# A change to a kernel

A Trainium2 kernel in raw Bass. Each change is traced through the code before it is run; then its result is given, and at the end why.

## The inputs

From the reference program:

~~~python
D_MODEL = 1024
BATCH = 1
SEQ = 1024
DEPTH = 1
PLE_DIM = 256
N_HEADS = 16
N_KV_HEADS = 2
HEAD_DIM = 64
GROUP = N_HEADS // N_KV_HEADS
ATTN_WIDTH = N_HEADS * HEAD_DIM
KV_WIDTH = N_KV_HEADS * HEAD_DIM
CONV_WIDTH = D_MODEL
CONV_KERNEL = 31
WINDOW = 128
BLOCK = 128
ROPE_DIM = HEAD_DIM // 4
ROPE_THETA = 500000.0
N_BRANCH = 2
EPS = 1e-6
MAX_POS_OFFSET = 1024
COL_SIZES = (CONV_WIDTH, CONV_WIDTH, CONV_WIDTH,
             ATTN_WIDTH, KV_WIDTH, KV_WIDTH, ATTN_WIDTH,
             D_MODEL, D_MODEL)
IN_WIDTH = sum(COL_SIZES)
kernel_name = "hybrid_conformer_conv_swa_sink_gated_merge"
_drawn_inputs = setup_inputs
def setup_inputs(seed: int = 0) -> dict:
    key = jax.random.key(seed)
    ks = jax.random.split(key, 20)
    f32 = jnp.float32
    x = jax.random.normal(ks[0], (BATCH, SEQ, D_MODEL), f32)
    p = jax.random.normal(ks[1], (DEPTH, BATCH, SEQ, PLE_DIM), f32)
    offsets = jax.random.randint(ks[2], (BATCH, 1), 0, MAX_POS_OFFSET, dtype=jnp.int32)
    positions = offsets + jnp.arange(SEQ, dtype=jnp.int32)[None, :]
    w_in = jax.random.normal(ks[3], (DEPTH, D_MODEL, IN_WIDTH), f32) * D_MODEL ** -0.5
    ln_pre = 1.0 + 0.05 * jax.random.normal(ks[4], (DEPTH, D_MODEL), f32)
    ln_post = 1.0 + 0.05 * jax.random.normal(ks[5], (DEPTH, D_MODEL), f32)
    w_dw = jax.random.normal(ks[6], (DEPTH, CONV_KERNEL, CONV_WIDTH), f32) * CONV_KERNEL ** -0.5
    b_dw = 0.02 * jax.random.normal(ks[7], (DEPTH, CONV_WIDTH), f32)
    conv_ln_g = 1.0 + 0.05 * jax.random.normal(ks[8], (DEPTH, CONV_WIDTH), f32)
    conv_ln_b = 0.02 * jax.random.normal(ks[9], (DEPTH, CONV_WIDTH), f32)
    w_pw = jax.random.normal(ks[10], (DEPTH, CONV_WIDTH, CONV_WIDTH), f32) * CONV_WIDTH ** -0.5
    sinks = 0.5 * jax.random.normal(ks[11], (DEPTH, N_HEADS), f32)
    w_br_conv = jax.random.normal(ks[12], (DEPTH, CONV_WIDTH, D_MODEL), f32) * CONV_WIDTH ** -0.5
    w_br_attn = jax.random.normal(ks[13], (DEPTH, ATTN_WIDTH, D_MODEL), f32) * ATTN_WIDTH ** -0.5
    w_out = jax.random.normal(ks[14], (DEPTH, D_MODEL, D_MODEL), f32) * D_MODEL ** -0.5
    w_ple_gate = jax.random.normal(ks[15], (DEPTH, D_MODEL, D_MODEL), f32) * D_MODEL ** -0.5
    w_ple_proj = jax.random.normal(ks[16], (DEPTH, PLE_DIM, D_MODEL), f32) * PLE_DIM ** -0.5
    return {"x": x, "p": p, "positions": positions, "w_in": w_in, "ln_pre": ln_pre,
            "ln_post": ln_post, "w_dw": w_dw, "b_dw": b_dw, "conv_ln_g": conv_ln_g,
            "conv_ln_b": conv_ln_b, "w_pw": w_pw, "sinks": sinks, "w_br_conv": w_br_conv,
            "w_br_attn": w_br_attn, "w_out": w_out, "w_ple_gate": w_ple_gate,
            "w_ple_proj": w_ple_proj}
def setup_inputs(seed=0):
    import zlib
    import numpy as np
    out = dict(_drawn_inputs(seed))
    spreads = {}
    factors = {'conv_ln_b': 4.323, 'sinks': 8.0}
    for name, (base, spread) in spreads.items():
        noise = np.random.default_rng([zlib.crc32(name.encode()), seed]).standard_normal(out[name].shape)
        drawn = base * np.exp(spread * noise) if base else spread * noise
        out[name] = __import__('jax').numpy.asarray(drawn.astype(out[name].dtype))
    for name, factor in factors.items():
        out[name] = (out[name] * factor).astype(out[name].dtype)
    return out
~~~

## The kernel

This version passes the check below. Parts that the changes do not touch are left out, as marked.

~~~python
from contextlib import ExitStack
import concourse.bass as bass
from concourse import mybir
F32 = mybir.dt.float32
F32R = mybir.dt.float32r
I32 = mybir.dt.int32
U32 = mybir.dt.uint32
ALU = mybir.AluOpType
ACT = mybir.ActivationFunctionType
AX_X = mybir.AxisListType.X
P = 128
D = 1024
S = 1024
KT = D // P
HALF = 512
PLE_KT = 2
TAPS = 31
PAD = TAPS - 1
# ... lines 19 to 24 stand in the diff
LAST_PARTS = (slice(0, 128), slice(128, 512), slice(512, 768), slice(768, 1024))
NEG = -3.0e38
MAGIC = 12582912.0
TWO_PI = (6.28125, 0.0019350051879882812, 3.0199159819567e-07)
A0 = 0
K_TILE, V_TILE = 32, 33
Q0 = 34
C0 = 42
D0 = 50
# ... lines 34 to 49 left out
def build(nc, dram):
    with ExitStack() as ctx:
        def sem(name):
            return ctx.enter_context(nc.semaphore(name))
        KB = 1024
        start = (nc.sbuf_base + 31) // 32 * 32
        RA, RB, RC, RD, RE = (start + 32 * KB * j for j in range(5))
        W = start + 160 * KB
        G = W + 24 * KB
        def at(name, shape, dt, offset):
            return nc.alloc_sbuf_tensor_at(name, [P] + shape, dt, offset=offset)
# ... lines 61 to 64 left out
        qo = at("qo", [KT, S], F32, RD)
# ... lines 66 to 68 left out
        p_lo = at("p_lo", [PLE_KT, S], F32R, RD + 16 * KB)
        u_size = (4 * (PAD + S) + 31) // 32 * 32
        u = [at(f"u{j}", [PAD + S], F32, RD + 32 * KB - u_size * (2 - j)) for j in range(2)]
        wp_raw = at("wp_raw", [PLE_STEPS, KT * P], F32, RE)
        wp_hi = at("wp_hi", [PLE_STEPS, KT * P], F32R, RE + 8 * KB)
        wp_lo = at("wp_lo", [PLE_STEPS, KT * P], F32R, RE + 16 * KB)
        kdup = at("kdup", [2, S], F32, RE)
        vmix = at("vmix", [NB, P], F32, RE + 8 * KB)
        cos_t = at("cos_t", [S], F32, RE + 12 * KB)
        sin_t = at("sin_t", [S], F32, RE + 16 * KB)
        rtmp = at("rtmp", [S], F32, RE + 20 * KB)
        v_t = at("v_t", [S], F32, RE + 24 * KB)
        k_raw = at("k_raw", [S], F32, RE + 28 * KB)
        probs = [at(f"probs{g}", [HEADS // 2, P], F32, RE + KB * (24, 28)[g]) for g in range(2)]
# ... lines 83 to 88 stand in the diff
        merged = at("merged", [KT, S], F32, RA)
        c_hi = at("c_hi", [KT, S], F32R, RB)
        c_lo = at("c_lo", [KT, S], F32R, RC)
        y_hi = at("y_hi", [KT, S], F32R, RE)
# ... lines 93 to 96 left out
        x1_hi = at("x1_hi", [KT, S], F32R, RE)
# ... lines 98 to 101 left out
        w_hi = at("w_hi", [2, KT * P], F32R, W + 8 * KB)
        w_lo = at("w_lo", [2, KT * P], F32R, W + 16 * KB)
        tanh_t = at("tanh_t", [S], F32, G)
# ... lines 105 to 107 left out
        ring = at("ring", [2, S], F32, G + 4 * KB)
# ... lines 109 to 111 left out
        ident = at("ident", [P], F32, G + 20 * KB)
# ... lines 113 to 127 left out
        psg = ctx.enter_context(nc.psum_tensor("psg", [P, 2, S], F32))
        psb = ctx.enter_context(nc.psum_tensor("psb", [P, 4, HALF], F32))
# ... lines 130 to 145 left out
        ps_free = [sem("ps_free0"), sem("ps_free1")]
# ... lines 147 to 149 left out
        tanh_ready = sem("tanh_ready")
# ... lines 151 to 170 left out
        conv_done = sem("conv_done")
        csum_done = sem("csum_done")
        x_again = [sem(f"x_again{n}") for n in range(4)]
        ple_loaded = sem("ple_loaded")
# ... lines 175 to 180 stand in the diff
        unpacked = [sem(f"unpacked{n}") for n in range(2)]
        last_roped = sem("last_roped")
        rope_done = sem("rope_done")
        k_dup = sem("k_dup")
# ... lines 185 to 192 left out
        turned = sem("turned")
        pt_masked = sem("pt_masked")
        pt_copied = sem("pt_copied")
        pv_done = sem("pv_done")
        o_ready = sem("o_ready")
# ... lines 198 to 201 left out
        stored = sem("stored")
        XT, XR, PT, WALL, COLS, CONST, POS, SINKS, OUT = (dram[n] for n in (
            "xT", "x_rows", "pT", "weights", "cols", "masks", "positions", "sinks_b", "outT"))
        GATES, PLE = dram["gates"], dram["ple"]
# ... lines 206 to 213 stand in the diff
            return cols[:, k + COL[name]:k + COL[name] + 1]
        class Chain:
            def __init__(self, eng, s):
                self.eng, self.s, self.base, self.n = eng, s, 0, 0
            def step(self, ins):
# ... lines 219 to 222 left out
            def enter(self, i, per, first=0):
                self.before, self.per = self.base + self.n, per
                self.base, self.n = (i - first) * per + self.before, 0
# ... lines 226 to 232 left out
        def ple_freed(t):
            slot = ple_slot(t)
# ... lines 235 to 244 left out
        def _(sp):
            def load_weights(step, slot, need=None):
                if need is not None:
                    sp.wait_ge(w_lo_ready, need)
                sp.dma_start(w_raw[:, slot, :], WALL[:, step, :]).then_inc(w_loaded[slot], 16)
# ... lines 250 to 253 left out
            sp.dma_start(p_raw[:, 0, 0:HALF], PT[:, 0, 0:HALF]).then_inc(p_loaded[0], 16)
            sp.dma_start(p_raw[:, 0, HALF:], PT[:, 0, HALF:]).then_inc(p_loaded[1], 16)
            sp.dma_start(wp_raw[:, 0, FIRST:], WALL[:, 0, FIRST:]).then_inc(wp_loaded[0], 16)
            sp.dma_start(p_raw[:, 1, :], PT[:, 1, :]).then_inc(p_loaded[2], 16)
            for c in range(NB):
                if c == 2:
                    sp.dma_start(wp_raw[:, 1, :], WALL[:, 1, :]).then_inc(wp_loaded[1], 16)
                if c == 4:
                    sp.dma_start(ident[:], CONST[:, 0, :]).then_inc(ident_loaded, 16)
# ... lines 263 to 280 left out
            def pack(j):
                n, c = pack_of(j)
                sp.wait_ge(ps_free[j % 2], (Q0 + j) // 2 + 5)
                for par in range(2):
                    sp.dma_start(packs[n][32 * c + 16 * par:32 * c + 16 * par + ROT, :],
                                 qo[par * HD:par * HD + ROT, j, :]).then_inc(packed[n], 16)
            def unpack(n):
                sp.wait_ge(rope_done, n + 1)
                for j in range(3 * n, 3 * n + 3):
                    c = pack_of(j)[1]
                    for par in range(2):
                        sp.dma_start(qo[par * HD:par * HD + ROT, j, :],
                                     packs[n][32 * c + 16 * par:32 * c + 16 * par + ROT, :]).then_inc(unpacked[n], 16)
            sp.wait_ge(ps_free[0], K_TILE // 2 + 5)
            for g in range(2):
                for half in range(2):
                    sp.dma_start(kdup[half * HD + ROT:(half + 1) * HD, g, :],
                                 k_raw[g * HD + ROT:(g + 1) * HD, :]).then_inc(k_dup, 16)
# ... lines 299 to 301 left out
            for g in range(2):
                sp.dma_start(packs[0][ROT * g:ROT * g + ROT, :], k_raw[g * HD:g * HD + ROT, :]).then_inc(packed[0], 16)
# ... lines 304 to 307 left out
            for g in range(2):
                for half in range(2):
                    sp.dma_start(kdup[half * HD:half * HD + ROT, g, :], packs[0][ROT * g:ROT * g + ROT, :]).then_inc(k_dup, 16)
# ... lines 311 to 333 left out
        def _(pe):
            def product(slot, rhs_hi, rhs_lo, ready=None, kts=KT, wslot=0, wk=0, halves=(0, 1), beside=None):
                for k in range(kts):
# ... lines 337 to 341 left out
                    for n, (w, r) in enumerate(passes):
                        for h in halves:
                            mm = nc.tensor.matmul(psg[:, slot, h * HALF:(h + 1) * HALF],
# ... lines 345 to 348 left out
            def first_pair():
                order = [(slot, k) for k in range(KT - 3) for slot in range(2)]
                order += [(slot, k) for slot in range(2) for k in range(KT - 3, KT)]
                for slot, k in order:
# ... lines 353 to 357 left out
                    for n, (w, r) in enumerate(((w_hi, h_hi), (w_lo, h_hi), (w_hi, h_lo))):
                        if slot == 0 and n == 2:
                            pe.wait_ge(lo_ready, k + 1)
                        for h in range(2):
                            mm = nc.tensor.matmul(psg[:, slot, h * HALF:(h + 1) * HALF], w[:, slot, k * P:(k + 1) * P],
# ... lines 363 to 374 left out
            def late_pair(first, rhs_hi, rhs_lo, ready, half):
# ... lines 376 to 378 left out
                for slot, k in order:
# ... lines 380 to 384 left out
                    for n, (w, r) in enumerate(((w_hi, rhs_hi), (w_lo, rhs_hi), (w_hi, rhs_lo))):
                        mm = nc.tensor.matmul(psg[:, slot, cols_h], w[:, slot, k * P:(k + 1) * P], r[:, k, cols_h],
# ... lines 387 to 399 left out
            def mean_square(ready, count, blocks=range(NB), bank=2):
                pe.wait_ge(ready, count)
                for c in blocks:
                    mm = nc.tensor.matmul(psb[:, bank, c:c + 1], sums[:, c * P:(c + 1) * P], ones[:, 0:1],
                                          start=True, stop=True)
                mm.then_inc(msq_done, 1)
            def broadcast(n, banks=(0, 1), source=diag, first=0):
                pe.wait_ge(diag_ready, n)
                dg = source[:].rearrange("p c q -> p (c q)")
                for h, bank in enumerate(banks, first):
                    mm = nc.tensor.matmul(psb[:, bank, :], ones[:], dg[:, h * HALF:(h + 1) * HALF], start=True, stop=True)
                mm.then_inc(bcast_done, 1)
            def ple_pass(t, k, n, h):
                slot = ple_slot(t)
# ... lines 414 to 416 left out
                mm = nc.tensor.matmul(out, w[:, t // 4, cols_k], r[:, k, h * HALF:(h + 1) * HALF],
                                      start=(k == 0 and n == 0), stop=(k == PLE_KT - 1 and n == 2))
                if (k, n, h) == (PLE_KT - 1, 2, 1):
                    mm.then_inc(tile_done, 1)
# ... lines 421 to 461 left out
            def turn_values(k):
# ... lines 463 to 465 left out
                for c in range(NB):
                    mm = nc.tensor.transpose(psb[:, 2 + c // 4, (c % 4) * P:(c % 4 + 1) * P], v_t[:, c * P:(c + 1) * P], ident[:])
                mm.then_inc(v_turned, 1)
# ... lines 469 to 471 left out
            def scores(p, jp):
# ... lines 473 to 478 left out
                if p == 1 and jp == 0:
                    pe.wait_ge(last_roped, 2)
                if p == 3 and jp == 0:
                    pe.wait_ge(last_roped, 3)
                if p == 9 and jp == 0:
                    pe.wait_ge(last_roped, 4)
                if p == 13 and jp == 0:
                    pe.wait_ge(last_roped, 5)
                if i == 0:
                    pe.wait_ge(v_ready, 4)
                if 1 <= p <= 2:
                    pe.wait_ge(prev_used, i - 1)
# ... lines 491 to 502 stand in the diff
                                                  kdup[rows, g, keys:keys + width], start=True, stop=True)
                mm.then_inc(scores_done, 1)
            def turn(p):
                g = p % 2
# ... lines 507 to 538 stand in the diff
                n, h = divmod(p, 2)
                t = C0 + n
                half = slice(h * HALF, (h + 1) * HALF)
                scores(p, 0)
# ... lines 543 to 558 stand in the diff
                                              start=(k == 0 and m == 0), stop=(k == KT - 1 and m == 2))
                mm.then_inc((half_done, tile_done)[h], 1)
            for p in range(2 * NB):
                attention(p)
            def attention_end(k):
                if k == 1:
                    turn(2 * NB - 1)
                elif k == 4:
                    outputs(2 * NB - 1)
            def conv_mean(k):
                if k != 1:
                    return
                pe.wait_ge(csum_done, KT + 1)
                for h in range(2):
                    mm = nc.tensor.matmul(psb[:, h, :], ones[:], sums[:, h * HALF:(h + 1) * HALF], start=True, stop=True)
                mm.then_inc(mean_done, 1)
            outputs(2 * NB - 2)
            pe.wait_ge(half_free, NB)
            pe.wait_ge(ps_free[1], D0 // 2 + 4)
            tile(D0 // 2, 0, h_hi, h_lo, beside=attention_end)
            pe.wait_ge(o_ready, 2 * NB)
            tile(D0 // 2, 1, h_hi, h_lo, beside=conv_mean)
            pairs(D0 + 2, D0 + 6, h_hi, h_lo)
            tile(D0 // 2 + 3, 0, h_hi, h_lo, beside=lambda k: mean_square(var_summed, KT + 1) if k == 1 else None)
            tile(D0 // 2 + 3, 1, h_hi, h_lo, beside=lambda k: broadcast(3, source=diag_ln) if k == 1 else None)
            pairs(E0, F0, o_hi, o_lo, KT)
            pairs(F0, G0, c_hi, c_lo, 2 * KT)
# ... lines 586 to 595 left out
        def _(pool):
# ... lines 597 to 612 left out
            nc.gpsimd.tensor_scalar(cos_t[:], cos_t[:], -2.0, 1.0, ALU.mult, ALU.add).then_inc(trig_ready, 1)
            nc.gpsimd.tensor_scalar(sin_t[:], sin_t[:], cols[:, COL_SGN:COL_SGN + 1], None, ALU.mult).then_inc(trig_ready, 1)
# ... lines 615 to 620 left out
        def _(act):
            def settled():
                act.nop(nofuse=True)
            def high(a2, j):
                act.wait_ge(w_loaded[j % 2], (a2 + j // 2) * 16 + 16)
                act.wait_ge(tile_done, a2 * 2 + (j + KT - 1))
                nc.scalar.activation(w_hi[:, j % 2, :], w_raw[:, j % 2, :], ACT.Copy).then_inc(w_hi_ready, 1)
            def product_done(a2, j):
                act.wait_ge(tile_done, a2 * 2 + (j + KT + 1))
            def read_out(a2, j):
                act.wait_ge(ps_free[j], a2 + 5)
            def split_high(dst, k, src, scale=1.0):
                settled()
                nc.scalar.activation(dst[:, k, :], src, ACT.Copy, scale=scale).then_inc(hi_ready, 1)
            def spill(dst, slot):
                act.dma_start(dst, ring[:, slot, :]).then_inc(spilled[slot], 16)
            act.wait_ge(w_first_loaded, 16)
            nc.scalar.activation(wp_hi[:, 0, 0:FIRST], wp_raw[:, 0, 0:FIRST], ACT.Copy).then_inc(w_first_hi, 1)
            for n, (k, part) in enumerate(P_PARTS):
                if n == 2:
                    act.wait_ge(wp_loaded[0], 16)
                    nc.scalar.activation(wp_hi[:, 0, FIRST:], wp_raw[:, 0, FIRST:], ACT.Copy).then_inc(w_hi_ready, 1)
                act.wait_ge(p_loaded[min(n, 2)], 16)
                nc.scalar.activation(p_hi[:, k, part], p_raw[:, k, part], ACT.Copy).then_inc(p_hi_ready, 1)
            def read_ple(t):
                slot = ple_slot(t)
                src = psb[:, 2:4, :].rearrange("p b s -> p (b s)") if slot is None else psg[:, slot, :]
                act.wait_ge(tile_done, t + 1)
                nc.scalar.activation(ple_out[:, t, :], src, ACT.Copy).then_inc(ple_freed(t), PLE_FREES[t])
# ... lines 650 to 653 left out
            def first_high(j):
                act.wait_ge(w_loaded[j], 16)
                nc.scalar.activation(w_hi[:, j, :], w_raw[:, j, :], ACT.Copy).then_inc(w_hi_ready, 1)
# ... lines 657 to 662 left out
            nc.scalar.activation(wp_hi[:, 1, :], wp_raw[:, 1, :], ACT.Copy).then_inc(w_hi_ready, 1)
# ... lines 664 to 674 left out
            def glu_and_merge(i, first=False):
# ... lines 676 to 678 left out
                nc.scalar.activation(tanh_t[:], psg[:, 0, :], ACT.Tanh, scale=0.5).then_inc(ps_free[0], 1)
# ... lines 680 to 684 left out
                nc.scalar.activation(ring[:, 0, :], psg[:, 0, :], ACT.Tanh, scale=0.5).then_inc(ps_free[0], 1)
# ... lines 686 to 691 left out
                nc.scalar.activation(ring[:, 1, :], psg[:, 1, :], ACT.Tanh, scale=0.5).then_inc(ps_free[1], 1)
# ... lines 693 to 698 left out
            nc.scalar.activation(v_t[:], cos_t[:], ACT.Sin, scale=0.5).then_inc(sin_ready, 1)
# ... lines 700 to 702 left out
            nc.scalar.activation(k_raw[:], psg[:, 0, :], ACT.Copy).then_inc(ps_free[0], 1)
# ... lines 704 to 706 left out
            nc.scalar.activation(v_t[:], psg[:, 1, :], ACT.Copy).then_inc(ps_free[1], 1)
            def query_pair(i, conv_over=False):
                for j in range(2):
# ... lines 710 to 714 left out
                    nc.scalar.activation(qo[:, i * 2 + j, :], psg[:, j, :], ACT.Copy).then_inc(ps_free[j], 1)
# ... lines 716 to 718 left out
            upper_half, lower_half = slice(0, HD), slice(HD, P)
            nc.scalar.activation(vmix[upper_half], turned_values[upper_half], ACT.Copy).then_inc(v_ready, 1)
            nc.scalar.activation(vmix[lower_half, 1:], turned_values[lower_half, 0:NB - 1], ACT.Copy).then_inc(v_ready, 1)
            nc.scalar.activation(vmix[lower_half, 0, :], turned_values[lower_half, 0, :], ACT.Copy).then_inc(v_ready, 1)
            query_pair(1)
            query_pair(2, True)
            nc.scalar.activation(v_last[lower_half], turned_values[lower_half, NB - 1, :], ACT.Copy).then_inc(v_ready, 1)
            query_pair(KT // 2 - 1)
# ... lines 727 to 733 stand in the diff
                if p > 1:
                    act.wait_ge(turned, p - 1)
                for h in range(8):
                    head = slice(8 * g + h, 8 * g + h + 1)
                    src = probs[g][:, h, :] if p < 2 else score_banks(h // 4)[:, h % 4, P:]
                    ex = nc.scalar.activation(probs[g][:, h, :], src, ACT.Exp, bias=nmax[:, head], scale=SCALE,
                                              accum_out=denom[:, head])
                    if p > 1 and h % 4 == 3:
                        ex.then_inc(scores_read, 1)
                g8 = slice(8 * g, 8 * g + 8)
                nc.scalar.activation(esink[:, g8], esink[:, g8], ACT.Exp).then_inc(exp_done, 1)
# ... lines 745 to 766 stand in the diff
                if h == 1:
                    high((C0 + n) // 2, n % 2 + 2)
            for p in range(2 * NB):
                if p > 0:
                    gate_half(p - 1)
                if p == 0:
                    high(C0 // 2, 1)
# ... lines 774 to 790 left out
            def square_conv(c):
# ... lines 792 to 794 left out
                nc.scalar.activation(ring[:, c % 2, :], conv[:, c, :], ACT.Square).then_inc(sq_made, 1)
            for m in range(KT):
# ... lines 797 to 799 left out
                nc.scalar.activation(tanh_t[:], psg[:, j, :], ACT.Tanh, scale=0.5).then_inc(tanh_ready, 1)
# ... lines 801 to 806 left out
            def load_gate(r, slot, a2):
                act.wait_ge(ps_free[slot], a2 + 4)
                act.dma_start(ring[:, slot, :], GATES[:, r, :]).then_inc(gate_loaded[slot], 16)
            def norm_tanh(k):
# ... lines 811 to 813 left out
                nc.scalar.activation((tanh_t, work)[k % 2][:], conv[:, k, :], ACT.Tanh, bias=half_b[:, k:k + 1],
                                     scale=half_g[:, k:k + 1]).then_inc(ln_tanh, 1)
# ... lines 816 to 847 left out
            def x_back(h, k):
                act.dma_start(x_ring[:, k % 4, :], XT[:, k, h * HALF:(h + 1) * HALF]).then_inc(x_again[k % 4], 16)
            for k in range(4):
                x_back(0, k)
            def w_out_tile(a2, j, m, h):
                half = slice(h * HALF, (h + 1) * HALF)
# ... lines 854 to 857 left out
                nc.scalar.activation(square[:], psg[:, j, half], ACT.Square).then_inc(ps_free[j], 1)
                high(a2, j + 2)
            def x1_high(h, k):
                half = slice(h * HALF, (h + 1) * HALF)
                act.wait_ge(full_ready, (3 + h) * KT + k + 1)
                nc.scalar.activation(x1_hi[:, k, half], wout[:, k, half], ACT.Copy).then_inc(hi_ready, 1)
                if (h, k) < (1, KT - 4):
                    x_back(h + (k + 4) // KT, (k + 4) % KT)
            def gate_tile(a2, j, m, h, more=True):
                half = slice(h * HALF, (h + 1) * HALF)
# ... lines 868 to 891 left out
        def _(dve):
            own = Chain(dve, vec)
            stt = nc.vector.scalar_tensor_tensor
# ... lines 895 to 928 left out
            def read_ple(t):
                slot = ple_slot(t)
# ... lines 931 to 939 left out
            first, second = slice(0, NB // 2), slice(NB // 2, NB)
# ... lines 941 to 951 left out
            for k in range(KT + 1):
                if k < KT:
                    dve.wait_ge(x_loaded[k], 16)
                    stt(conv[:, k, :], conv[:, k, :], col("ln_pre", k), banks01, ALU.mult, ALU.mult).then_inc(full_ready, 1)
# ... lines 956 to 980 left out
            def conv_input(i):
# ... lines 982 to 985 left out
                stt(u[i % 2][:, PAD:], tanh_t[:], 1.0, psg[:, 1, :], ALU.add, ALU.mult).then_inc(ps_free[1], 1)
            def add_to_mean(i):
                dve.wait_ge(conv_done, i + 2)
                dve.wait_ge(csum_done, i + 1)
                nc.vector.tensor_tensor(sums[:], sums[:], conv[:, i, :], ALU.add).then_inc(csum_done, 1)
            def conv_steps():
                for i in range(KT):
# ... lines 993 to 1010 left out
                    nc.vector.tensor_tensor(acc, acc, work[:], ALU.add).then_inc(conv_done, 1)
# ... lines 1012 to 1023 left out
            def rope(n, rows, columns, loaded):
                t, rotated = packs[n][0:rows, columns], rtmp[0:rows, columns]
                dve.wait_ge(packed[n], loaded)
                dve.wait_ge(trig_ready, 2)
                dve.nop(nofuse=True)
                own.step(nc.vector.stream_shuffle(rotated, t, swap))
                own.wait()
                own.step(nc.vector.tensor_tensor(rotated, rotated, sin_t[0:rows, columns], ALU.mult))
# ... lines 1032 to 1040 stand in the diff
                    dve.wait_ge(last_roped, before)
                own.wait()
                own.step(nc.vector.stream_shuffle(rotated, t, swap))
                own.wait()
                own.step(nc.vector.tensor_tensor(rotated, rotated, sin_t[:, columns], ALU.mult))
                own.step(nc.vector.tensor_tensor(kept, t, cos_t[:, columns], ALU.mult))
                own.wait()
                own.step(nc.vector.tensor_tensor(t[0:ROT], kept[0:ROT], rotated[0:ROT], ALU.add))
                nc.vector.tensor_tensor(t[HD:HD + ROT], kept[HD:HD + ROT], rotated[HD:HD + ROT], ALU.add).then_inc(last_roped, 1)
# ... lines 1050 to 1062 left out
            def maxima(p, jp):
# ... lines 1064 to 1067 left out
                if n == 0:
                    four_scores = probs[g][:, 4 * jp:4 * jp + 4, :]
                    stt(four_scores, heads(upper_q[:], 4), NEG, score_banks(jp)[:, :, P:], ALU.mult, ALU.add).then_inc(prev_used, 1)
                else:
                    four_scores = score_banks(jp)[:, :, P:]
                    nc.vector.copy_predicated(four_scores, heads(upper_q[:].bitcast(U32), 4),
                                              score_banks(jp)[:, :, 0:P]).then_inc(prev_used, 1)
# ... lines 1075 to 1084 left out
            def normalise(p):
# ... lines 1086 to 1088 left out
                own.step(nc.vector.tensor_tensor(denom[:, g8], denom[:, g8], esink[:, g8], ALU.add))
                own.wait()
                own.step(nc.vector.reciprocal(rden[:, g8], denom[:, g8]))
                own.wait()
                for jp in range(2):
                    hs = four(g, jp)
                    four_probs = probs[g][:, 4 * jp:4 * jp + 4, :]
                    nc.vector.tensor_tensor(four_probs, four_probs,
                                            rden[:, hs].rearrange("p (h a) -> p h a", a=1).to_broadcast([P, 4, P]),
                                            ALU.mult).then_inc(probs_ready, 1)
            def mask_turned(p, side):
# ... lines 1100 to 1106 stand in the diff
                                        ALU.mult).then_inc(pt_masked, 1)
            def gate_half(p):
                n, h = divmod(p, 2)
# ... lines 1110 to 1117 stand in the diff
                    tile_low(C0 + n + 2)
            def value_steps():
                dve.wait_ge(v_ready, 4)
                upper_half, lower_half = slice(0, HD), slice(HD, P)
                nc.vector.tensor_tensor(vstep[upper_half], vmix[upper_half, 0:NB - 1, :], vmix[upper_half, 1:NB, :],
                                        ALU.subtract).then_inc(vstep_ready, 1)
                nc.vector.tensor_tensor(vstep[lower_half, 0:NB - 2, :], vmix[lower_half, 2:NB, :], vmix[lower_half, 1:NB - 1, :],
                                        ALU.subtract).then_inc(vstep_ready, 1)
                nc.vector.tensor_tensor(vstep[lower_half, NB - 2, :], v_last[lower_half], vmix[lower_half, NB - 1, :],
                                        ALU.subtract).then_inc(vstep_ready, 1)
            for p in range(2 * NB):
# ... lines 1129 to 1131 left out
                if p > 0:
                    gate_half(p - 1)
                if p == 0:
                    rope_in_place(KT - 1, LAST_PARTS[0], 1)
# ... lines 1136 to 1144 stand in the diff
                    mask_turned(p - 1, 0)
                    next_low(p - 1)
                    mask_turned(p - 1, 1)
                normalise(p)
# ... lines 1149 to 1152 left out
            def centre(c):
                dve.wait_ge(mean_done, 1)
                stt(conv[:, c, :], banks01, -1.0 / D, conv[:, c, :], ALU.mult, ALU.add).then_inc(centred, 1)
            def add_to_variance(c):
                dve.wait_ge(sq_made, c + 1)
                dve.wait_ge(var_summed, c + 1)
                nc.vector.tensor_tensor(sums[:], sums[:], ring[:, c % 2, :], ALU.add).then_inc(var_summed, 1)
            own.wait()
            for m in range(KT):
# ... lines 1162 to 1165 left out
                dve.wait_ge(tanh_ready, m + (2 * KT + 1))
                stt(work[:], tanh_t[:], 1.0, psg[:, j, :], ALU.add, ALU.mult).then_inc(ps_free[j], 1)
                tile_low(D0 + m + 2)
                dve.wait_ge(ps_free[j], a2 + 5)
                nc.vector.tensor_tensor(qo[:, m, :], qo[:, m, :], work[:], ALU.mult).then_inc(full_ready, 1)
# ... lines 1171 to 1177 left out
            def norm_scale(k):
                dve.wait_ge(bcast_done, 3)
                nc.vector.tensor_tensor(conv[:, k, :], conv[:, k, :], banks01, ALU.mult).then_inc(ln_scaled, 1)
            def norm_finish(k):
# ... lines 1182 to 1184 left out
                stt(conv[:, k, :], (tanh_t, work)[k % 2][:], 1.0, conv[:, k, :], ALU.add, ALU.mult).then_inc(ln_full, 1)
# ... lines 1186 to 1190 left out
            for m in range(KT):
# ... lines 1192 to 1202 left out
                stt(merged[:, m, :], ring[:, j, :], 1.0, psg[:, j, :], ALU.add, ALU.mult).then_inc(ps_free[j], 1)
                tile_low(E0 + m + 2)
            c_low(KT - 1)
            with dve.Fori(0, KT // 2) as i:
                for j in range(2):
# ... lines 1208 to 1210 left out
                    nc.vector.tensor_tensor(work[:], psg[:, j, :], ring[:, j, :], ALU.mult).then_inc(ps_free[j], 1)
                    low(i * 2 + (j + F0 + 2 + PLE_STEPS), j)
                    split_low(y_lo, y_hi, m, work[:], m + (3 * KT + 1), 0.5)
            with dve.Fori(0, KT // 2) as i:
                for j in range(2):
# ... lines 1216 to 1218 left out
                    stt(work[:], ring[:, j, :], 1.0, psg[:, j, :], ALU.add, ALU.mult).then_inc(ps_free[j], 1)
                    dve.wait_ge(ps_free[j], i + (G0 // 2 + 5))
                    nc.vector.tensor_tensor(merged[:, m, :], merged[:, m, :], work[:], ALU.add).then_inc(full_ready, 1)
# ... lines 1222 to 1225 left out
            def add_square(a2, j, m, h):
                half = slice(h * HALF, (h + 1) * HALF)
                dve.wait_ge(ps_free[j], a2 + 5)
                dve.wait_ge(sq_used, m + h * KT)
                nc.vector.tensor_tensor(sums[:, half], sums[:, half], square[:], ALU.add).then_inc(sq_used, 1)
            def x1_full(h, k):
                half = slice(h * HALF, (h + 1) * HALF)
# ... lines 1233 to 1236 left out
                nc.vector.tensor_tensor(wout[:, k, half], wout[:, k, half], x_ring[:, k % 4, :], ALU.add).then_inc(full_ready, 1)
            def x1_low(h, k):
                half = slice(h * HALF, (h + 1) * HALF)
# ... lines 1240 to 1247 left out
            def gate_tiles(h, ms):
                half = slice(h * HALF, (h + 1) * HALF)
# ... lines 1250 to 1281 left out
def kernel(x, p, positions, w_in, ln_pre, ln_post, w_dw, b_dw, conv_ln_g, conv_ln_b,
# ... lines 1283 to 1291 left out
    first = np.stack([glu, val, gconv, gattn], axis=2).reshape(P, 4 * KT, KT * P)
# ... lines 1293 to 1323 left out
~~~

## The check

Each version is built for the chip and then run in the instruction-level simulator with its race detector on. The run must end, and the outputs must be finite and agree with the reference within bounds. A version can fail by a data race, a semaphore race, a deadlock, NaN or inf, wrong values, a read of memory that it has not written, or a refusal by the build. The simulator fills memory that was never written with NaN and refuses most reads of bytes that still belong to an earlier tile. The race detector takes semaphore waits and drains, with what follows from them, as order. Queue order serves between TensorE's matmuls and transposes, except in the row-tile case below; on another engine it does not order a compute instruction's write after an earlier compute instruction's read, whatever the distance. It also counts as data races, when nothing orders them, two engines on one PSUM bank and 32-partition quadrant, reads included; two matmuls from different row tiles of one tiling mode into one bank and quadrant; and two Pool instructions in which different Q7 cores both read or both write the same 16 partitions, the cores being counted from each operand's start partition. A wait on an engine's compute instruction covers its earlier compute instructions. Most reads of SBUF or PSUM bytes last written under another tensor's name are refused, padding included.

## Change 1, to the kernel above

~~~diff
--- before.py
+++ after.py
@@ -19,6 +19,7 @@
 HEADS = 16
 NB = S // P
 HD = 64
+SUB = 32
 EPS = 1e-6
 SCALE = HD ** -0.5
 ROT = 16
@@ -83,6 +84,7 @@
         packs = [at(f"pack{n}", [S], F32, RE + 24 * KB) for n in range(2)]
         pt_all = at("pt_all", [2, HEADS // 2, HD], F32, G + 12 * KB)
         pt_prev = at("pt_prev", [HEADS // 2, HD], F32, RE + 20 * KB)
+        gate_val = at("gate_val", [HALF], F32, RE + 22 * KB)
         vstep = at("vstep", [NB - 1, P], F32, RE + 12 * KB)
         o_hi = at("o_hi", [KT, S], F32R, RE)
         o_lo = at("o_lo", [KT, S], F32R, RD)
@@ -175,6 +177,7 @@
         vstep_ready = sem("vstep_ready")
         half_done = sem("half_done")
         half_free = sem("half_free")
+        gated = sem("gated")
         mean_done = sem("mean_done")
         centred = sem("centred")
         packed = [sem(f"packed{n}") for n in range(2)]
@@ -206,8 +209,20 @@
         banks01 = psb[:, 0:2, :].rearrange("p b s -> p (b s)")
         def score_banks(jp):
             return psb[:, 2 * jp:2 * jp + 2, :].rearrange("p b (h k) -> p (b h) k", h=2)
-        turn_banks = psg[:, 1, :].rearrange("p (side h q) -> p side h q", side=2, h=HEADS // 2)
-        out_banks = psg[:, 1, :].rearrange("p (side m q) -> p m side q", side=2, m=HEADS // 2)[:, 0:HEADS // 4]
+        psg_banks = psg[:].rearrange("p slot (b c) -> p (slot b) c", b=2)
+        QUARTER = HALF // 2
+        LAST_P = 2 * NB - 1
+        def turn_place(p, side, jp):
+            if side == 0:
+                return 2, jp * QUARTER
+            if p == LAST_P:
+                return 3, jp * QUARTER
+            return ((p % 2, 3)[jp], 0)
+        def out_banks(p):
+            if p >= LAST_P - 1:
+                return slice(2, 4), 0
+            x = (p + 1) % 2
+            return slice(x, 4, 3 - x), QUARTER
         def four(g, jp):
             return slice(8 * g + 4 * jp, 8 * g + 4 * jp + 4)
         def col(name, k):
@@ -491,12 +506,12 @@
                 elif p > 2:
                     pe.wait_ge(scores_read, i - 5)
                 for j2 in range(2):
-                    for sub in range(1 if n == 0 else 2):
+                    for sub in range(1 if n == 0 else P // SUB):
                         for par in range(2):
                             rows = slice(par * HD, par * HD + HD)
-                            queries = slice(n * P, (n + 1) * P) if n == 0 else slice(n * P + sub * HD, n * P + sub * HD + HD)
-                            out_rows = slice(0, P) if n == 0 else slice(sub * HD, sub * HD + HD)
-                            first, width = (P, P) if n == 0 else (sub * HD, 2 * P - HD)
+                            queries = slice(n * P, (n + 1) * P) if n == 0 else slice(n * P + sub * SUB, n * P + sub * SUB + SUB)
+                            out_rows = slice(0, P) if n == 0 else slice(sub * SUB, sub * SUB + SUB)
+                            first, width = (P, P) if n == 0 else (sub * SUB, P + SUB)
                             keys = n * P - P + first
                             mm = nc.tensor.matmul(psb[out_rows, 2 * jp + par, j2 * 2 * P + first:j2 * 2 * P + first + width],
                                                   qo[rows, 4 * g + 2 * jp + j2, queries],
@@ -507,32 +522,48 @@
                 pe.wait_ge(probs_ready, 2 * p + 2)
                 if p == 0:
                     pe.wait_ge(ps_free[1], C0 // 2 + 4)
+                if p < LAST_P:
+                    half_evicted(p)
                 else:
                     pe.wait_ge(o_ready, p)
-                for h in range(HEADS // 2):
-                    for side in range(2):
-                        queries = slice(side * HD, side * HD + HD)
-                        mm = nc.tensor.transpose(turn_banks[:, side, h, :], probs[g][queries, h, :], ident[queries, queries])
+                for jp in range(2):
+                    for h in range(4):
+                        for side in range(2):
+                            queries = slice(side * HD, side * HD + HD)
+                            bank, first = turn_place(p, side, jp)
+                            mm = nc.tensor.transpose(psg_banks[:, bank, first + h * HD:first + h * HD + HD],
+                                                     probs[g][queries, 4 * jp + h, :], ident[queries, queries])
                 mm.then_inc(turned, 1)
-            def out_of(side, par):
-                return psg[par * HD:(par + 1) * HD, 1, side * HALF:side * HALF + 4 * HD]
+            def half_evicted(p):
+                n, h = divmod(p, 2)
+                if h == 0:
+                    pe.wait_ge(half_free, n + 1)
+                else:
+                    pe.wait_ge(ps_free[n % 2], (C0 + n) // 2 + 5)
+            def out_of(p, side, par):
+                banks, first = out_banks(p)
+                return psg_banks[par * HD:(par + 1) * HD, banks, first:first + QUARTER][:, side]
             def heads_of(turned_rows, par):
                 return turned_rows.rearrange("p (jp par j) q -> p par jp (j q)", jp=2, par=2)[:, par]
             def outputs(p):
                 n, g = divmod(p, 2)
                 gs = slice(g * HD, (g + 1) * HD)
+                if p < LAST_P - 1:
+                    half_evicted(p + 1)
+                if p > 0:
+                    pe.wait_ge(o_ready, p)
                 if n > 0:
                     pe.wait_ge(pt_masked, 2 * p - 2)
                     pe.wait_ge(vstep_ready, 3)
                     for side in range(2):
                         rows = slice(side * HD, side * HD + HD)
                         for par in range(2):
-                            nc.tensor.matmul(out_of(side, par), vstep[rows, n - 1, gs], heads_of(pt_prev[rows], par),
+                            nc.tensor.matmul(out_of(p, side, par), vstep[rows, n - 1, gs], heads_of(pt_prev[rows], par),
                                              start=True, stop=False)
-                pe.wait_ge(pt_copied, p + 1)
+                pe.wait_ge(pt_copied, 2 * p + 2)
                 for side in range(2):
                     for par in range(2):
-                        mm = nc.tensor.matmul(out_of(side, par), vmix[:, n, gs], heads_of(pt_all[:, side], par),
+                        mm = nc.tensor.matmul(out_of(p, side, par), vmix[:, n, gs], heads_of(pt_all[:, side], par),
                                               start=(n == 0), stop=True)
                 mm.then_inc(pv_done, 1)
             def attention(p):
@@ -543,16 +574,16 @@
                 scores(p, 1)
                 if p > 1:
                     outputs(p - 2)
+                if p > 2:
+                    turn(p - 1)
                 if h == 0:
                     pe.wait_ge(w_lo_ready, t + PLE_STEPS + 1)
                 if n == 0:
                     pe.wait_ge(ps_free[0], C0 // 2 + 4)
-                elif h == 0:
-                    pe.wait_ge(half_free, n)
                 else:
-                    pe.wait_ge(ps_free[(t - 1) % 2], (t - 1) // 2 + 5)
+                    half_evicted(p - 2)
                 for k in range(KT):
-                    if p > 0 and k == (6 if p == 1 else 5 if p == 2 else 2):
+                    if (p, k) in ((1, 6), (2, 5)):
                         turn(p - 1)
                     for m, (w, r) in enumerate(((w_hi, h_hi), (w_lo, h_hi), (w_hi, h_lo))):
                         mm = nc.tensor.matmul(psg[:, 0, half], w[:, t % 2, k * P:(k + 1) * P], r[:, k, half],
@@ -727,7 +758,12 @@
             def copy_turned(p):
                 act.wait_ge(turned, p + 1)
                 act.wait_ge(pv_done, p)
-                nc.scalar.activation(pt_all[:], turn_banks, ACT.Copy).then_inc(pt_copied, 1)
+                for side in range(2):
+                    banks = slice(2 + side, 3 + side) if side == 0 or p == LAST_P else slice(p % 2, 4, 3 - p % 2)
+                    n = banks.step or 1
+                    width = HALF if n == 1 else QUARTER
+                    nc.scalar.activation(pt_all[:, side].rearrange("p (a h) q -> p a (h q)", a=HALF // width),
+                                         psg_banks[:, banks, 0:width], ACT.Copy).then_inc(pt_copied, 1)
             def exps(p):
                 g = p % 2
                 act.wait_ge(max_ready, p + 1)
@@ -745,22 +781,24 @@
             def copy_outputs(p):
                 n, g = divmod(p, 2)
                 act.wait_ge(pv_done, p + 1)
-                nc.scalar.activation(qo[:, 4 * g:4 * g + 4, n * P:(n + 1) * P].rearrange("p m (b q) -> p m b q", b=2),
-                                     out_banks, ACT.Copy).then_inc(o_ready, 1)
+                banks, first = out_banks(p)
+                nc.scalar.activation(qo[:, 4 * g:4 * g + 4, n * P:(n + 1) * P].rearrange("p m (b q) -> p b m q", b=2),
+                                     psg_banks[:, banks, first:first + QUARTER].rearrange("p b (m q) -> p b m q", m=4), ACT.Copy).then_inc(o_ready, 1)
             def gate_half(p):
                 n, h = divmod(p, 2)
                 half = slice(h * HALF, (h + 1) * HALF)
                 if h == 0:
                     act.wait_ge(half_done, n + 1)
-                    if n > 0:
-                        act.wait_ge(half_free, n)
                 else:
                     product_done((C0 + n) // 2, n % 2)
-                    if n > 0:
-                        act.wait_ge(ps_free[(n - 1) % 2], (C0 + n - 1) // 2 + 5)
+                if p > 1:
+                    act.wait_ge(gated, p - 1)
                 nc.scalar.activation(tanh_t[:, half], psg[:, 0, half], ACT.Tanh, scale=0.5).then_inc(tanh_ready, 1)
+                if p > 0:
+                    act.wait_ge(gated, p)
+                nc.scalar.activation(gate_val[:], psg[:, 0, half], ACT.Copy).then_inc((half_free, ps_free[n % 2])[h], 1)
             def spill_gate(n):
-                read_out((C0 + n) // 2, n % 2)
+                act.wait_ge(gated, 2 * n + 2)
                 spill(GATES[:, n + KT, :], n % 2)
             def next_high(p):
                 n, h = divmod(p, 2)
@@ -1032,9 +1070,9 @@
                 own.step(nc.vector.tensor_tensor(t, t, cos_t[0:rows, columns], ALU.mult))
                 own.wait()
                 nc.vector.tensor_tensor(t, t, rotated, ALU.add).then_inc(rope_done, 1)
-            def rope_in_place(j, columns, before, kept=None):
+            def rope_in_place(j, columns, before, kept=None, rotated=None):
                 dve.wait_ge(ps_free[j % 2], (Q0 + j) // 2 + 5)
-                t, rotated = qo[:, j, columns], rtmp[:, columns]
+                t, rotated = qo[:, j, columns], rtmp[:, columns] if rotated is None else rotated
                 kept = work[:, columns] if kept is None else kept
                 dve.wait_ge(rope_done, 2)
                 if before:
@@ -1100,7 +1138,7 @@
                 if p < 2:
                     return
                 rows = slice(side * HD, side * HD + HD)
-                dve.wait_ge(pt_copied, p + 1)
+                dve.wait_ge(pt_copied, 2 * p + 1 + side)
                 dve.wait_ge(pv_done, p)
                 nc.vector.tensor_tensor(pt_prev[rows], pt_all[rows, side],
                                         mixed[rows, rows].rearrange("p (a q) -> p a q", a=1).to_broadcast([HD, HEADS // 2, HD]),
@@ -1110,8 +1148,11 @@
                 half = slice(h * HALF, (h + 1) * HALF)
                 dve.wait_ge(tanh_ready, p + 1)
                 dve.wait_ge(spilled[n % 2], (n // 2) * 16 + 16 * 8)
-                stt(ring[:, n % 2, half], tanh_t[:, half], 1.0, psg[:, 0, half], ALU.add, ALU.mult).then_inc(
-                    (half_free, ps_free[n % 2])[h], 1)
+                if h == 0:
+                    dve.wait_ge(half_free, n + 1)
+                else:
+                    dve.wait_ge(ps_free[n % 2], (C0 + n) // 2 + 5)
+                stt(ring[:, n % 2, half], tanh_t[:, half], 1.0, gate_val[:], ALU.add, ALU.mult).then_inc(gated, 1)
             def next_low(p):
                 n, h = divmod(p, 2)
                 if h == 1:
@@ -1136,9 +1177,9 @@
                     rope_in_place(KT - 1, LAST_PARTS[1], 2)
                 if p == 1:
                     tile_low(C0 + 1)
-                    rope_in_place(KT - 1, LAST_PARTS[2], 3, rtmp[:, 0:2 * P])
+                    rope_in_place(KT - 1, LAST_PARTS[2], 3, rtmp[:, 0:2 * P], rtmp[:, 2 * P:4 * P])
                 if p == 2:
-                    rope_in_place(KT - 1, LAST_PARTS[3], 4, rtmp[:, 0:2 * P])
+                    rope_in_place(KT - 1, LAST_PARTS[3], 4, rtmp[:, 0:2 * P], rtmp[:, 2 * P:4 * P])
                 if p == 3:
                     value_steps()
                 if p > 0:
~~~

### Trace

1. The diff, hunk by hunk.
- `SUB = 32` is a new constant.
- `gate_val` takes 2 KiB at RE+22K.
- `gated` is a new semaphore.
- `psg_banks` views psg as four banks: 0,1 are slot 0 and 2,3 are slot 1. `turn_place` and `out_banks` replace the fixed views.
- `scores` uses four sub-blocks of 32 queries, with width 160.
- `turn` places its transposes by `turn_place`, and its waits change.
- `half_evicted` waits on `half_free` or `ps_free[n % 2]`. `out_of` and `outputs` take p, with `o_ready` and `pt_copied` counts.
- `attention` issues `turn(p - 1)` before the gate product for p > 2.
- ACT: `copy_turned` becomes two instructions, `copy_outputs` has new banks, and `gate_half` copies psg to `gate_val`. `spill_gate` waits on `gated`.
- DVE: `rope_in_place` takes `rotated`, `mask_turned` has new counts, and `gate_half` reads `gate_val`.

2. Scores: do the 160 columns cover the window? For sub = s, rows 32s..32s+31 get columns 32s..32s+159. Row r keeps column P+j for j <= r and takes column j for j > r. The largest j kept is 32s+31, column 32s+159, which is written. The smallest j taken is at least 32s+1, also written. The columns that are not written are discarded by `copy_predicated`. They were touched earlier by `broadcast` (banks 0,1) and `turn_values` (banks 2,3) on all 128 rows, so the full-width read finds written bytes.

3. Row tiles in scores: `rows` starts at 0 or 64, and the bank is `2 * jp + par`. Each row tile keeps its own bank. The output starts at partitions 0, 32, 64, 96, which the Trainium skill's TensorE page lists as the legal column positions.

4. Row tiles in `turn`: side 0 goes to bank 2. Side 1 goes to bank p%2 for jp 0 and bank 3 for jp 1, or to bank 3 alone at p = 15. No bank receives both sides. In `outputs`, side 0 lands in the first bank of `out_banks` and side 1 in bank 3; the vmix matmuls use all 128 rows and follow on the same queue. The vstep matmuls of row tiles 0 and 64 are therefore in different banks.

5. `gate_val` bytes: rtmp spans RE+20K to RE+24K, `pt_prev` is RE+20K..22K, `gate_val` RE+22K..24K. From p = 1 the in-place rope is moved to `rtmp[:, 0:2 * P]` and `rtmp[:, 2 * P:4 * P]`, bytes 0..2K. At p = 0 it uses columns 0:512, also the lower 2K. The first write of `gate_val` is in ACT `gate_half(0)`, before DVE reads it behind `half_free`. Full-width ropes come earlier, in lines left out. Overwriting `gate_val` waits `gated >= p`, which is DVE's read of the previous half. `tanh_t` halves wait `gated >= p - 1`: the half two steps back. Both counts agree with one `gated` increment per half.

6. `pt_copied`: two increments per p. `mask_turned(p, side)` waits 2p+1+side, and `outputs` waits 2p+2. The shapes match: `pt_all[:, side]` is 8×64 = 512 elements, split as (2, 256) or (1, 512), and bank slices 0,3 or 1,3 give two banks of 256.

7. Could the vstep matmuls of `outputs(p)` meet `copy_turned(p)` in bank 3? They stand before the `pt_copied` wait. For n > 0 they wait `pt_masked >= 2p - 2`; at p = 2 that is 2, both sides of `mask_turned(2)`, which themselves waited `pt_copied` 5 and 6. The copy is over.

8. Could `turn(p)` meet `copy_outputs(p - 1)`? Attention(p+1) issues `scores`, then `outputs(p - 1)`, then `turn(p)`. Take p = 4, in attention(5):
- `outputs(3)` has x = (3+1)%2 = 0, so it writes banks 0 and 3, columns 256:512, and raises `pv_done` to 4.
- ACT `copy_outputs(3)` waits `pv_done >= 4`, then reads banks 0 and 3 on all partitions and raises `o_ready` to 4.
- `turn(4)` writes bank 2, bank 0 (columns 0:256) and bank 3 (columns 0:256).

The same banks 0 and 3 are thus read by ACT and written by PE. Which wait separates them?

9. The waits of `turn(4)`: `probs_ready >= 10` and `half_evicted(4)`, that is `half_free >= 3`. The old `else: pe.wait_ge(o_ready, p)` now belongs to `if p < LAST_P`, so only p = 15 keeps it. The `o_ready` wait inside `outputs(3)` asks for 3, which is the copy of `outputs(2)`, and stands earlier. The wait for `o_ready` 4 comes in `outputs(4)`, in attention(6), too late.

10. Is the order implied some other way?
- `half_free` 3 comes from ACT `gate_half(4)`. `outputs(3)` itself calls `half_evicted(p + 1)` = half 4, so that increment precedes `outputs(3)`, and hence precedes `copy_outputs(3)`. It cannot cover it.
- `probs_ready` 10 comes from DVE `normalise(4)`, after `exps(4)`. `scores(5, 1)`, i = 11, waits `scores_read >= 6`, which is reached when `exps(4)` ends (p = 2, 3, 4 give two each). So `exps(4)` also precedes `outputs(3)`, and `copy_outputs(3)` sits behind `exps(4)`.
- Of DVE's printed work before `normalise(4)`, `mask_turned(3)` asks `pv_done >= 3` only. Lines 1086 to 1088 of `normalise` are left out; nothing printed shows `o_ready` there.

No printed chain leads from the end of `copy_outputs(3)` to `turn(4)`.

11. Different columns do not help: the Trainium skill's PSUM page says two engines on one bank × quadrant collide even at disjoint columns, a TensorE write against a ScalarE read included. The check counts it as a data race. Earliest case: `turn(1)` in attention(2) at k = 5 writes banks 1, 2, 3, with `outputs(0)` just issued to banks 1 and 3. It waits only `probs_ready` 4 and `ps_free` for half 1, the latter already awaited by `outputs(0)`. Five k steps of product lie between, but that is time and not order. From p = 2 to p = 14, `turn` follows `outputs` immediately.

12. Remaining places. Product p+2 into bank p%2 comes after `outputs(p)`, which waits `o_ready >= p`, so `copy_outputs(p - 1)` is finished, and after `pt_copied` 2p+2. `copy_turned(p)` overwriting `pt_all` waits `pv_done >= p` for PE. DVE's masks of p-1 precede `normalise(p)`, which `turned` follows. No cycle shows in the printed waits: `turn(p - 1)` needs half p-1 evicted, and that product is issued in attention(p-1). At the end, `outputs(14)` and `turn(15)` use banks 2,3, and `turn(15)` waits `o_ready` 15, so that pair is ordered.

13. Weighing: arithmetic, shapes, addresses and counts hold. The one fault is the lost `o_ready` wait in `turn(p)` for 1 <= p < 15, leaving ACT's `copy_outputs(p - 1)` and PE's transposes unordered in bank p%2 and bank 3. The values would probably be right if the copy wins, yet the detector goes by order. The forecast is a data race on a PSUM bank; the remaining doubt lies in the unprinted waits.

Verdict before the run: it fails with a data race (chance of passing: 10 in 100).

### Result

The version failed with a data race.

~~~text
PsumBankConflict: PSUM bank conflict (core 0): Activation READ(psg) and the earlier PE WRITE(psg) both use PSUM bank 1, partitions 0-31, and nothing orders them: the earlier instruction is PE instruction #2267 and engine Activation is only synchronized with PE instructions through #2250.
Prior Instruction I-1178 :  PE Matmult out=[dt.float32@psg_set+512:[[2048, 128], [1, 64]]] in=[dt.float32@ident_103_set+8256:[[128, 64], [1, 64]], dt.float32@probs1_71_set+65536:[[1024, 64], [1, 128]]] start_tensor_calc=True stop_tensor_calc=True is_transpose=True tile_size=(64, 128) tile_position=(64, 0) 
Current Instruction I-3876 : ACT Activation wait:S[pv_done]>=1 out=[dt.float32@qo_53_set:[[8192, 128], [64, 2], [1024, 4], [1, 64]]] in=[dt.float32@psg_set+768:[[2048, 128], [1024, 2], [1, 256]], 0, 1, 0] func=ActivationFunctionType.Copy  update:S[o_ready]++1
~~~

## Trying a fix

Steps 8 to 11 found it: bank 1 is `turn(1)`'s side-1 place, PE #2267 its probs1 transpose from row tile 64, the Activation `copy_outputs(0)`, waiting `pv_done` 1. The change left `o_ready` under `else`; the wait must return for every p above 0, beside `half_evicted`.

~~~diff
--- before.py
+++ after.py
@@ -525,5 +525,5 @@
                 if p < LAST_P:
                     half_evicted(p)
-                else:
+                if p > 0:
                     pe.wait_ge(o_ready, p)
                 for jp in range(2):
~~~

`o_ready` reaches p when `copy_outputs(p - 1)` ends, so each transpose of `turn(p)` now follows that read of bank p%2 and bank 3. `outputs(p - 1)` is issued before `turn(p)` in every case, the tail included, and the kernel before the change held the same wait, so a deadlock is unlikely. The remaining risk is a second fault, such as one in the left-out Activation order or in the reuse of `tanh_t` and `gate_val`. Chance of passing: 83 in 100.

The patched version passed the check.

The pass confirms that the wait clears the fault and that the change hid no second fault from this check; the patched version was not run on a chip. It cures, giving up overlap of the transposes with the copy. At p = 15, where the wait had stayed, the banks are 2 and 3, not "bank p%2 and bank 3". The callers could wait instead, just before `turn(p - 1)`.

## Why change 1 failed

The rule comes from the check: two engines on one PSUM bank and quadrant must be ordered, reads included. Before the change, `turn` waited `o_ready` for every p above 0, so the copy had ended.

A chip is open to harm: the PSUM page says such a TensorE write and ScalarE read raise `PSUM_COLLISION`, and the reader mostly gets wrong data. Whether the accesses coincide in time is not run.

The trace in hindsight. The forecast of the trace was right. Step 9 decided it, by seeing that the `else` holding `o_ready` had been re-attached to `if p < LAST_P`. Step 11 gave the earliest case, `turn(1)` in attention(2), which is the reported one. Recounted and sound: `probs_ready >= 10`, `half_free >= 3`, `scores_read >= 6`, and `turn(4)` on banks 2, 0 and 3. Step 10 leaves out that `mask_turned(3)` also waits `pt_copied` 7 and 8; `outputs(3)` itself waits `pt_copied` 8, so these cannot cover `copy_outputs(3)` either. Step 10 rested partly on left-out lines of `normalise`. The failing run settles that doubt for p = 1, where no unseen wait orders the pair; it did not reach the later turns. The patched version passes with the wait at all of them, which agrees with step 13 that the lost wait was the one fault.

To carry over. When a new `if` is put in front of an existing `else`, list for which indices the wait under that `else` still runs. Then check that any two engines' accesses to one PSUM bank and quadrant are still ordered, reads included, even at disjoint columns.
